# A change to a kernel

A Trainium2 kernel in raw Bass. Each change is traced through the code before it is run; then its result is given, and at the end why.

## The inputs

From the reference program:

~~~python
D_MODEL = 1024
BATCH = 1
SEQ = 256
DEPTH = 2
D_MIX = D_MODEL
HG_WIDTH = D_MIX // 2
HG_HEAD_DIM = 128
HG_HEADS = HG_WIDTH // HG_HEAD_DIM
HG_CHUNK = 64
NSA_WIDTH = D_MIX - HG_WIDTH
NSA_HEAD_DIM = 64
NSA_HEADS = NSA_WIDTH // NSA_HEAD_DIM
NSA_KV_GROUPS = 2
NSA_HPG = NSA_HEADS // NSA_KV_GROUPS
CMP_BLOCK = 32
CMP_STRIDE = 16
CMP_HIDDEN = 128
SLC_BLOCK = 64
SLC_TOPK = 16
SLC_LOCAL = 2
WINDOW = 512
Q_BLOCK = 64
N_BUCKETS = 32
MAX_DISTANCE = 128
D_FF = ((8 * D_MODEL // 3 + 255) // 256) * 256
ALPHA = (2.0 * DEPTH) ** 0.25
BETA = (8.0 * DEPTH) ** -0.25
KV_W = NSA_KV_GROUPS * NSA_HEAD_DIM
SPLIT_SIZES = (HG_WIDTH, HG_WIDTH, HG_WIDTH, HG_WIDTH, NSA_WIDTH, KV_W, KV_W, KV_W, KV_W, KV_W, KV_W, 3 * NSA_HEADS)
D_IN = sum(SPLIT_SIZES)
NEG = -1e30
BIG = 1e9
PLE_DIM = 256
Q_BLOCK_2 = 128
EPS = 1e-6
MLA_HEADS = 8
MLA_Q_RANK = 256
MLA_KV_RANK = 128
MLA_NOPE = 64
MLA_ROPE = 32
MLA_V = 64
ROPE_THETA = 10000.0
DIFF_HEADS = 4
DIFF_QK = 64
DIFF_V = 128
def setup_inputs(seed=0):
    out = dict(first_inputs(seed))
    for name, value in second_inputs(seed + 1).items():
        if name != "x":
            out[name + "_2"] = value
    return out
def setup_inputs(seed=0):
    import zlib
    import numpy as np
    out = dict(_drawn_inputs(seed))
    spreads = {}
    factors = {'hg_lb_param': 3.218,
     'hg_norm_w': 8.0,
     'cmp_pos_k': 8.0,
     'cmp_pos_v': 8.0,
     'rel_bias': 6.722,
     'g_q_lora_2': 8.0,
     'g_kv_lora_2': 7.511,
     'g_mla_q_2': 8.0,
     'g_mla_k_2': 8.0,
     'lam_q2_2': 6.424,
     'lam_k2_2': 3.379,
     'g_win_q_2': 7.715,
     'g_win_k_2': 8.0,
     'conv_b_2': 4.36,
     'g_ple_in_2': 5.563}
    for name, (base, spread) in spreads.items():
        noise = np.random.default_rng([zlib.crc32(name.encode()), seed]).standard_normal(out[name].shape)
        drawn = base * np.exp(spread * noise) if base else spread * noise
        out[name] = jnp.asarray(drawn.astype(out[name].dtype))
    for name, factor in factors.items():
        out[name] = (out[name] * factor).astype(out[name].dtype)
    return out
~~~

## The kernel

This version passes the check below. Parts that the changes do not touch are left out, as marked.

~~~python
from contextlib import ExitStack
import numpy as np
import concourse.bass as bass
from concourse import mybir
F32 = mybir.dt.float32
F32R = mybir.dt.float32r
ACT = mybir.ActivationFunctionType
ALU = mybir.AluOpType
AX = mybir.AxisListType
P = 128
S = 256
T = S // P
D = 1024
KT = D // P
FF = 2816
FT = FF // P
L = 2
# ... lines 18 to 20 left out
ALPHA = (2.0 * L) ** 0.25
RING = 7
# ... lines 23 to 43 left out
def ffn_order():
    order = []
    for i in range(FT):
        order += [f"gate{i}", f"up{i}"]
        if LAG <= i < FT - TAIL + LAG:
            order.append(f"down{i - LAG}")
    return order + [f"down{i}" for i in range(FT - TAIL, FT)]
FIRST = 4
def ffn_order1():
    order = [f"first_gate{n}" for n in range(4)] + [f"first_up{n}" for n in range(4)]
    for i in range(FIRST, FT):
        order += [f"gate{i}", f"up{i}", f"down{i - TAIL}"]
    return order + [f"down{i}" for i in range(FT - TAIL, FT)]
UNITS1 += ffn_order1()
N1 = len(UNITS1)
UNITS2 = ([f"c{k}" for k in range(4)] + [f"dq{k}" for k in range(4)] + [f"dk{k}" for k in range(4)]
          + [f"dv{k}" for k in range(4)] + ["uq0", "uq1", "ukv"] + [f"sq{k}" for k in range(4)]
          + [f"skv{k}" for k in range(4)] + [f"gl{i}" for i in range(24)] + [f"br{i}" for i in range(12)]
          + [f"wo{k}" for k in range(8)] + ["pp0", "pp1"] + ffn_order() + [f"pg{k}" for k in range(8)])
N2 = len(UNITS2)
# ... lines 64 to 68 left out
def banks1(layer):
# ... lines 70 to 99 left out
    work("hq1", "cmp", "hq2")
    tick(5)
    out.extend([("os", 2), ("ow", 0)])
    work("hq3")
# ... lines 104 to 107 left out
    work("diag0", "diag1", "cross", "hg1", "level64", "cs0", "cs1", "hg2", "level32", banks=LATE)
    out.append(("ho", 4))
    work("p14", "p15", "level16", "cpt", "level8", "co0", "co1", "level4", "nt0", "nt1", banks=LATE)
    out.append(("hg3", 6))
# ... lines 112 to 115 left out
    work("yt00", "yt01", "yt10", "yt11", "gu4", "ht0", "ht1", *[f"gu{i}" for i in range(FIRST + 1, FT)])
    out.extend([("first_gate0", 0), ("first_gate1", 2), ("first_up0", 1), ("first_up1", 3), ("down0", 0), ("down1", 2)])
    return out
def banks2():
# ... lines 120 to 133 left out
    for i in range(ITEMS + 2):
# ... lines 135 to 146 left out
        if i < 24:
            work(f"gl{i}")
# ... lines 149 to 153 left out
    work("yt00", "yt01", "yt10", "yt11", *[f"gu{i}" for i in range(FT)])
# ... lines 155 to 158 left out
PARTS = [(0, 0, 512), (0, 512, 512), (1, 0, 512), (1, 512, 256), (1, 768, 256)]
def place(units):
    return {u: i for i, u in enumerate(units)}
class Layer:
    def __init__(self, block, reg):
        self.block, self.reg = block, reg
        self.index = block * L + reg
class Count:
    def __init__(self, sem, per_layer, before=0):
        self.sem, self.per, self.before = sem, per_layer, before
        self.seen = [0, 0]
    def __call__(self, at, n):
        base = self.before + (L * self.per[0] if at.block else 0)
        if self.per[at.block] == 0:
            return self.sem, base + n
        return self.sem, at.reg * self.per[at.block] + (base + n)
# ... lines 175 to 199 left out
PER_LAYER = dict(
    act_step=(10, 13), dve_step=(37, 89), pool_step=(0, 2),
    x_hi=(10, 20), x_ready=(8, 6), mean=(4, 0), rstd=(4, 0), y_part=(4, 0),
# ... lines 203 to 207 left out
    z_ready=(16, 24), p_ready=(16, 24), p_used=(14, 20), no_ready=(1, 0),
    gate_silu=(20, 22), h_hi=(22, 22), h_lo=(22, 22),
    pe_rounded=(0, 1), pe_split=(0, 1), ple_rstd=(0, 1), e_ready=(0, 1), gains_ready=(0, 1), lam_sums=(0, 1), lam_exp=(0, 1),
    x_rstd=(0, 6), y_ready=(0, 12), c_rstd=(0, 1), cn_ready=(0, 1),
    head_sq=(0, 4), head_ms=(0, 4), head_rstd=(0, 4), head_ready=(0, 4),
    qk_act=(0, 1), qk_dve=(0, 1), mla_squared=(0, 2), mla_ms=(0, 2), mla_rstd=(0, 2), mla_scaled=(0, 2),
    mla_roped=(0, 1), od_squared=(0, 1), od_rstd=(0, 1), sink_in=(0, 1), sink_exp=(0, 1), o3_ready=(0, 1),
# ... lines 215 to 221 stand in the diff
PARAM1 = dict(lbp=(0, 8), layer=(8, 1), gnorm=(9, 1), pos=(10, 32), w2k=(42, 64), w2v=(106, 64))
N_PARAM1 = 170
PARAM2 = dict(g_lora=(0, 3), g_dq=(3, 1), g_dk=(4, 1), g_sq=(5, 1), g_sk=(6, 1), g_do=(7, 1), conv=(8, 66),
              conv_b=(74, 22), g_mla=(96, 192), sink=(288, 8), lam_q=(296, 128), lam_k=(424, 128), lam_init=(552, 2))
N_PARAM2 = 554
def program(nc, stream, x_in, consts_in, onehot_in, rb_in, param1_in, rows1_in,
            pos_in, freq_in, band_in, param2_in, rows2_in, pe_in, out):
    ctx = ExitStack()
    base_units = [0, L * N1]
    n_units = [N1, N2]
    total_units = L * (N1 + N2)
    with ctx:
# ... lines 234 to 243 left out
        def sem(name):
            return ctx.enter_context(nc.semaphore(name))
        bank = [ctx.enter_context(nc.psum_tensor(f"bank{b}", [P, 512], F32)) for b in range(8)]
        raw = sb("raw", [P, RING, UNIT])
        w_hi = sb("w_hi", [P, RING, UNIT], F32R)
        w_lo = sb("w_lo", [P, RING, UNIT], F32R)
        W_LINE = (top[0] - 4 * RING * UNIT) % 512
# ... lines 251 to 328 left out
        gl = sb("gl", [P, 24, S])
        z_at = top[0]
        z2 = sb("z2", [P, 4, 512])
        sq2 = sb("sq2", [P, T, 512])
# ... lines 333 to 383 left out
            a, n = PARAM2[name]
            return param2[:, a:a + n]
        ident = const("ident")
        banks = Banks([sem(f"bank_full{b}") for b in range(8)], [sem(f"bank_free{b}") for b in range(8)],
                      [banks1(l) for l in range(L)] + [banks2() for l in range(L)])
        raw_full = [sem(f"raw_full{i}") for i in range(RING)]
# ... lines 390 to 403 stand in the diff
        POOL_SETUP = 6
        params_loaded = Count(sem("params_loaded"), (16, 0))
        hv_stored = Count(sem("hv_stored"), (16, 0))
        hv_loaded = [Count(sem(f"hv_loaded{i}"), (16 * (3 if i == 1 else 2), 0)) for i in range(3)]
        params2_loaded = Count(sem("params2_loaded"), (0, 16), 16)
        embedding_loaded = Count(sem("embedding_loaded"), (0, 16))
        norm_rows_loaded = Count(sem("norm_rows_loaded"), (32, 0))
        gain_loaded = Count(sem("gain_loaded"), (0, 64))
        def params(at):
            return params_loaded(at, 16)
        def last_parts(at):
            b = [bank[2], bank[3], bank[banks.bank(at, "zt00")]]
            return [(b[n][:, 0:width], c0, width) for n, (_, c0, width) in enumerate(PARTS[2:])]
        def x_begun(at, t):
            if at.index == 0:
                return x_ready(at, 0)
            return x_ready(at, 0 if t else -2 if at.index <= L else -1)
# ... lines 421 to 462 left out
            if n % 2:
                ins = eng.tensor_copy(target, source)
            else:
                ins = eng.activation(target, source, ACT.Copy)
            ins.then_inc(*banks.frees(at, f"mt{n}"))
        neg_max, sums2 = small2[:, 0:48], small2[:, 48:96]
# ... lines 469 to 477 stand in the diff
                self.block = 0
            def start(self, at):
                self.at, self.n = at, 0
            def __call__(self, ins):
                self.n += 1
                ins.then_inc(self.count.sem, 1)
                self.eng.wait_ge(*self.count(self.at, self.n))
# ... lines 485 to 488 left out
        def _(sp):
            def stream_unit(u, i):
                return sp.dma_start(raw[:, i, :], stream[u].rearrange("a p n -> (a p) n")).then_inc(raw_full[i], 16)
            def load_x(t):
                sp.dma_start(x[:, t, :], x_in[t * P:(t + 1) * P]).then_inc(x_in_sem[t], 16)
            load_x(0)
            sp.dma_start(ident, consts_in[:, 0:P]).then_inc(ident_in_sem, 16)
            for i in range(RING):
                stream_unit(slice(i, i + 1), i)
                if i == 0:
                    sp.dma_start(onehot[:], onehot_in).then_inc(small_in, 16)
                    sp.dma_start(rb[:], rb_in).then_inc(small_in, 16)
                elif i == 1:
# ... lines 502 to 509 stand in the diff
            unit_after(0)
            unit_after(1)
            sp.wait_ge(rev_stored, 16)
            for (c0, n, first) in ((0, P, 2 * P - 1), (P, S, P - 1)):
                sp.dma_start(bias[:, :, c0:c0 + n], bass.AP(rev_dram.tensor, first, [[383, P], [P * 384, NH], [1, n]])
                             ).then_inc(bias_loaded, 16)
            for i in range(2, RING):
                unit_after(i)
            sp.dma_start(param2[:], param2_in[0]).then_inc(params2_loaded.sem, 16)
            sp.dma_start(pos_i[:], pos_in).then_inc(pos_loaded, 16)
            sp.dma_start(freq[:], freq_in).then_inc(pos_loaded, 16)
# ... lines 521 to 528 stand in the diff
                sp.wait_ge(*c["ple_done"](last, n + 1))
                sp.dma_start(out[t * P:(t + 1) * P, c0:c0 + cn], x[:, t, c0:c0 + cn]).then_inc(stored, 16)
            sp.wait_ge(stored, 16 * len(PARTS))
            sp.wait_ge(params2_loaded.sem, 16 + 16 * L)
        class Splitter:
            def __init__(self, eng, part):
                self.eng, self.part = eng, part
            def start(self, at):
                self.at, self.next = at, RING - 1 if at.index else 0
            def upto(self, end):
                for u in range(self.next, end):
                    i = u % RING
                    if self.part == "hi":
                        self.eng.wait_ge(*unit_landed(self.at, u))
                        self.eng.wait_ge(*unit_begun(self.at, u - RING + 2))
                        self.eng.activation(w_hi[:, i, :], raw[:, i, :], ACT.Copy).then_inc(hi_done.sem, 1)
# ... lines 545 to 552 stand in the diff
        def unit_landed(at, u):
            rounds = base_units[at.block] // RING + u // RING + 1
            return raw_full[u % RING], at.reg * (16 * (n_units[at.block] // RING)) + 16 * rounds
        @block.tensor
        def _(pe):
            def use_unit(at, u):
                pe.wait_ge(*lo_taken(at, u))
            def feature_major(at, u, target, hi, lo, kts, begin=True, w0=0, k0=0, rounded=None, split=None):
                if begin:
                    use_unit(at, u)
                i = u % RING
                for n in range(0, kts, 4):
                    if rounded:
                        rounded(n // 4)
                    for k, (a, b) in enumerate(((w_hi, hi), (w_lo, hi), (w_hi, lo))):
                        if k == 2 and split:
                            split(n // 4)
                        for kt in range(n, n + 4):
                            mm = pe.matmul(target, a[:, i, w0 + kt * P:w0 + (kt + 1) * P], b[:, k0 + kt, :],
                                           start=kt + k == 0, stop=k == 2 and kt == kts - 1)
                            if begin and kt + k == 0:
                                mm.then_inc(unit_begun.sem, 1)
                return mm
            def token_major(at, u, targets, hi, lo, kt0, kts, width, first, last, tiles=range(T), begins=True,
# ... lines 577 to 579 left out
                i, ends, begun = u % RING, [], not begins
                for t in tiles:
                    for k, (a, b) in enumerate(((hi, w_hi), (hi, w_lo), (lo, w_hi))):
# ... lines 583 to 586 left out
                        for j in range(kts):
                            for (target, c0, cn) in targets[t]:
# ... lines 589 to 592 left out
                                if not begun:
                                    mm.then_inc(unit_begun.sem, 1)
# ... lines 595 to 625 left out
            def feed_forward(at, uid, hidden_hi, hidden_lo, yt_first):
# ... lines 627 to 632 left out
                for i in range(FT):
# ... lines 634 to 640 left out
                    if LAG <= i < FT - TAIL + LAG:
# ... lines 642 to 646 left out
                        token_major(at, uid[f"down{k}"], wide(0), hidden_hi, hidden_lo, k % TAIL, 1, D, k == 0, False,
                                    split=lambda: pe.wait_ge(*c["h_lo"](at, k + 1)))
                assert (FT - TAIL) % TAIL == 2
                last_down(at, uid, hidden_hi, hidden_lo)
            def last_down(at, uid, hidden_hi, hidden_lo):
                for t in range(T):
                    for n, k in enumerate(range(FT - TAIL, FT)):
                        pe.wait_ge(*c["h_hi"](at, k + 1))
                        ends = token_major(at, uid[f"down{k}"], wide(0), hidden_hi, hidden_lo, k % TAIL, 1, D, False,
                                           k == FT - 1, [t], (n == 0) == (t == 0),
                                           lambda: pe.wait_ge(*c["h_lo"](at, k + 1)))
                    ends[0].then_inc(*banks.fills(at, f"down{t}"))
            def first_block(at):
                uid = place(UNITS1)
                def x_turned(t):
                    tile_turned(at, "xt", t, x, lambda h: pe.wait_ge(*x_ready(at, 2 * t + h - 3)))
# ... lines 663 to 695 left out
                def hidden(kv, half):
# ... lines 697 to 703 left out
                    for j in range(8):
                        w = slice(j * P, (j + 1) * P)
                        for k, a in enumerate((w_hi, w_lo)):
                            mm = pe.matmul(b[:, 0:64], a[:, u % RING, w],
                                           blocks_hl[:, kv, half * 8 + j].rearrange("p two n -> p (two n)"),
                                           start=half + j + k == 0, stop=half == 1 and j == 7 and k == 1)
                            if j + k == 0:
                                mm.then_inc(unit_begun.sem, 1)
# ... lines 712 to 849 left out
                projections(["hq2"])
                nsa_tick(5)
                projections(["hq3"])
# ... lines 853 to 857 left out
                pe.wait_ge(*banks.read(at, "hq3"))
# ... lines 859 to 863 left out
                projections(["hg1"])
# ... lines 865 to 882 left out
                projections(["hg2"])
# ... lines 884 to 908 left out
                projections(["hg3"])
                pe.wait_ge(*banks.free(at, "mix0"))
                pe.wait_ge(*x_hi(at, 5))
                token_major(at, uid["wo4"], wide(0), n_t_hi, n_t_lo, 0, 1, D, True, False, [0],
# ... lines 913 to 916 left out
                token_major(at, uid["wo4"], wide(0), n_t_hi, n_t_lo, 0, 1, D, True, False, [1], False)
# ... lines 918 to 937 left out
                for t in range(T):
                    tile_turned(at, "yt", t, x, lambda h: pe.wait_ge(*x_ready(at, 2 * t + h + 1)))
# ... lines 940 to 950 left out
                for i in range(FIRST, FT):
# ... lines 952 to 965 left out
                    token_major(at, uid[f"down{k}"], wide(0), hs_hi, hs_lo, k % TAIL, 1, D, k == 0, False,
                                split=lambda: pe.wait_ge(*c["h_lo"](at, k + 1)))
                last_down(at, uid, hs_hi, hs_lo)
            def second_block(at):
# ... lines 970 to 1025 left out
                for t in range(T):
                    pe.wait_ge(*banks.free(at, f"ukv{t}"))
                    token_split(at, [uid["ukv"]], t, wide(0), c_t_hi, c_t_lo, 2, 1, D, True, True
                                ).then_inc(*banks.fills(at, f"ukv{t}"))
# ... lines 1030 to 1103 left out
                for i in range(ITEMS + 3):
# ... lines 1105 to 1122 left out
                    if i < 24:
                        pe.wait_ge(*banks.free(at, f"gl{i}"))
                        feature_major(at, uid[f"gl{i}"], bank[banks.bank(at, f"gl{i}")][:, 0:S], x_t_hi, x_t_lo, KT
                                      ).then_inc(*banks.fills(at, f"gl{i}"))
# ... lines 1127 to 1163 left out
                if at.reg + 1 == L:
# ... lines 1165 to 1174 left out
                for t in range(T):
# ... lines 1176 to 1179 left out
                    else:
                        for part in parts:
                            for k in range(4, 8):
                                end = token_major(at, uid[f"pg{k}"], [[], [part]], x_t_hi, x_t_lo, k, 1, D,
                                                  False, k == 7, [1], False)
                            end[0].then_inc(pg_part, 1)
            for l in range(L):
                first_block(Layer(0, l))
            for l in range(L):
                second_block(Layer(1, l))
        @block.scalar
        def _(act):
            step = Step(act, c["act_step"])
            split = Splitter(act, "hi")
            def load_params(at):
                if at.index:
                    act.wait_ge(*x_ready(at, 0))
                act.dma_start(param1[:], param1_in[at.reg]).then_inc(params_loaded.sem, 16)
            def load_norm_rows(at, which):
                act.wait_ge(*(x_ready(at, 4) if which else c["no_ready"](at, 1)))
# ... lines 1200 to 1232 left out
            def first_block(at):
# ... lines 1234 to 1406 left out
                for t in range(T):
# ... lines 1408 to 1410 left out
                    act.nop().then_inc(*banks.frees(at, f"first_gate{t}"))
# ... lines 1412 to 1418 left out
                for i in range(FIRST, FT):
# ... lines 1420 to 1433 left out
                    if i >= TAIL:
                        act.wait_ge(*unit_begun(at, uid[f"down{i - TAIL}"] + 2))
# ... lines 1436 to 1450 left out
            def load_embedding(at):
                act.wait_ge(*banks.full(at, "omla"))
                act.dma_start(pe_t[:], pe_in[at.reg]).then_inc(embedding_loaded.sem, 16)
# ... lines 1454 to 1456 left out
            def rms_square(at, which, t):
                act.wait_ge(*(x_ready(at, 2 * which - 1 + t) if which else x_begun(at, t)))
# ... lines 1459 to 1497 left out
            def second_block(at):
# ... lines 1499 to 1555 left out
                for i in range(ITEMS + 2):
                    if i < ITEMS:
# ... lines 1558 to 1565 left out
                        if i >= MLA:
                            act.wait_ge(*c["p_ready"](at, i + 1))
                            act.nop().then_inc(*banks.frees(at, f"s{i}"))
# ... lines 1569 to 1630 left out
                for i in range(FT):
# ... lines 1632 to 1637 left out
                    if i >= TAIL:
                        act.wait_ge(*unit_begun(at, uid[f"down{i - TAIL}"] + 2))
                    act.activation(hs2_hi[:, i % TAIL, :], hs2[:, i % 2, :], ACT.Copy).then_inc(c["h_hi"].sem, 1)
                act.wait_ge(*c["conv_ready"](at, FT))
                act.dma_start(param2[:], param2_in[at.reg + 1]).then_inc(params2_loaded.sem, 16)
# ... lines 1643 to 1672 left out
                else:
                    for n in range(2, len(PARTS)):
                        _, c0, n_c = PARTS[n]
# ... lines 1676 to 1685 left out
        def _(dve):
# ... lines 1687 to 1710 left out
            def rest_of_bank(at, name, hi_count, hi, target):
                dve.wait_ge(*x_hi(at, hi_count))
                dve.tensor_tensor(target, bank[banks.bank(at, name)][:].rearrange("p (k s) -> p k s", s=S),
                                  hi.bitcast(F32), ALU.subtract).then_inc(*banks.frees(at, name))
# ... lines 1715 to 1724 left out
            def layer_norm(at, which, sums, t, between=None, later=None):
# ... lines 1726 to 1749 left out
                for h in range(2):
                    cols = slice(h * 512, h * 512 + 512)
                    dve.scalar_tensor_tensor(x[:, t, cols], y1[:, t, cols], stat[:, 8 + t:9 + t], rows1[:, 1, cols],
                                             ALU.mult, ALU.add).then_inc(x_ready.sem, 1)
            def first_block(at):
# ... lines 1755 to 1757 left out
                if at.index == 0:
# ... lines 1759 to 1762 left out
                    dve.nop().then_inc(*banks.frees(at, "rev"))
                    split.upto(1)
                    rest_of_half(at, "xt", 0, 0, 0)
                    split.upto(2)
                    rest_of_half(at, "xt", 0, 1, 0)
                    rest_of_tile(at, "xt", 1, 0)
                    split.upto(4)
# ... lines 1770 to 1775 left out
                dve.tensor_tensor(lbc[:, 20:24], a0, m, ALU.subtract)
                dve.tensor_tensor(lbc[:, 24:28], a1, m, ALU.subtract).then_inc(c["lb_diff"].sem, 1)
# ... lines 1778 to 1794 left out
                step(dve.tensor_tensor(lb, lb, lbc[:, 20:24], ALU.subtract))
# ... lines 1796 to 1799 left out
                step(dve.tensor_tensor(omlz, oml, zero, ALU.subtract))
                dve.nop().then_inc(c["bounds"].sem, 1)
# ... lines 1802 to 1808 left out
                def decays(n):
# ... lines 1810 to 1813 left out
                    if n == 0:
                        v = e.rearrange("p (h t s) -> p h t s", h=HD, t=T)
                        b = log_f[:].rearrange("p h (t s) -> p h t s", t=T)
                        dve.tensor_tensor(v[:, :, 0, :], b[:, :, 0, P - 1:P].broadcast_to([P, HD, P]), b[:, :, 0, :],
                                          ALU.subtract)
                        dve.tensor_copy(v[:, :, 1, :], b[:, :, 1, :]).then_inc(c["decay_in"].sem, 1)
                    else:
# ... lines 1821 to 1824 left out
                        dve.tensor_tensor(v[:, :, 0, :], ref, b[:, :, 0, :], ALU.subtract)
                        dve.tensor_tensor(v[:, :, 1, :], b[:, :, 1, :], ref, ALU.subtract
                                          ).then_inc(c["decay_in"].sem, 1)
                def decayed_q(n):
# ... lines 1829 to 1832 left out
                    if n == 0:
                        dve.wait_ge(*banks.read(at, "hq3"))
# ... lines 1835 to 1860 left out
                def item_scores(i):
# ... lines 1862 to 1872 left out
                    dve.nop().then_inc(*banks.frees(at, f"s{i}"))
# ... lines 1874 to 1887 left out
                dve.tensor_tensor(blocks_lo, blocks[:], blocks_hi.bitcast(F32), ALU.subtract
# ... lines 1889 to 1906 left out
                dve.scalar_tensor_tensor(log_f[:], log_f[:], 0.0, t1[:], ALU.min, ALU.subtract
                                         ).then_inc(c["sig_in"].sem, 1)
                dve.wait_ge(*c["sig_in"](at, 1))
                dve.nop().then_inc(c["sig_in"].sem, 1)
# ... lines 1911 to 1957 left out
                split.ahead(uid["hq2"])
# ... lines 1959 to 1965 left out
                split.ahead(uid["hq3"])
                items(6)
                dve.wait_ge(*c["sig"](at, 2))
                dve.nop().then_inc(c["decay_in"].sem, 1)
# ... lines 1970 to 1979 left out
                split.ahead(uid["hg1"])
# ... lines 1981 to 1986 left out
                for g in range(2):
                    dve.wait_ge(*banks.full(at, f"cs{g}"))
                    dve.scalar_tensor_tensor(zc[:].rearrange("p (t g m) -> p t g m", t=T, g=2)[:, :, g, :],
                                             bank[banks.bank(at, f"cs{g}")][:, 0:P].rearrange("p (t m) -> p t m", t=T),
                                             -1.0, bias_c[:, :, 4 * g:4 * g + 4, :].rearrange("p t h n -> p t (h n)"),
                                             ALU.mult, ALU.subtract).then_inc(*banks.frees(at, f"cs{g}"))
# ... lines 1993 to 1996 left out
                dve.tensor_tensor(zc3, zc3, mc.unsqueeze(2).broadcast_to([P, 16, 16]), ALU.subtract
# ... lines 1998 to 2040 left out
                dve.nop().then_inc(c["no_ready"].sem, 1)
# ... lines 2042 to 2047 left out
                split.ahead(uid["wo4"])
# ... lines 2049 to 2064 left out
                for i in range(2):
                    dve.wait_ge(*c["ho_hi"](at, i + 1))
                    dve.tensor_tensor(o_t_lo[:, 2 * i:2 * i + 2, :], t1[:, 2 * i:2 * i + 2, :],
                                      o_t_hi[:, 2 * i:2 * i + 2, :].bitcast(F32), ALU.subtract).then_inc(c["ho_lo"].sem, 1)
# ... lines 2069 to 2080 left out
                for i in range(FIRST):
                    b = bank[banks.bank(at, f"ht{i // 2}")]
                    dve.wait_ge(*c["h_hi"](at, i // 2 * 2 + 2))
                    dve.tensor_tensor(hs_lo[:, i, :], b[:, i % 2 * S:(i % 2 + 1) * S], hs_hi[:, i, :].bitcast(F32), ALU.subtract
                                      ).then_inc(c["h_lo"].sem, 1)
                    if i % 2:
                        dve.wait_ge(*c["h_lo"](at, i + 1))
                        dve.nop().then_inc(*banks.frees(at, f"ht{i // 2}"))
                for i in range(FIRST, FT):
# ... lines 2090 to 2101 left out
                    dve.tensor_tensor(hs_lo[:, i % TAIL, :], hs[:, i % 2, :], hs_hi[:, i % TAIL, :].bitcast(F32), ALU.subtract
                                      ).then_inc(c["h_lo"].sem, 1)
                split.ahead(uid[f"down{FT - TAIL}"])
                if at.index == 0:
                    after = Layer(0, 1)
                    layer_norm(at, 1, "down", 0)
                    layer_norm(at, 1, "down", 1, lambda: rest_of_tile(after, "xt", 0, 0))
                    split.ahead(uid[f"down{FT - 3}"])
                    rest_of_tile(after, "xt", 1, 0)
                else:
                    after = Layer(1, 0)
                    layer_norm(at, 1, "down", 0)
                    layer_norm(at, 1, "down", 1, lambda: rms_apply(after, 0, 0), lambda: rest_of_tile(after, "xt", 0, 0))
                    split.ahead(uid[f"down{FT - 3}"])
                    rms_apply(after, 0, 1)
                    rest_of_tile(after, "xt", 1, 0)
                split.ahead(N1 - 1)
# ... lines 2119 to 2126 left out
            def rest_gained(at, name, hi_count, hi, target, gain, kts=2):
                dve.wait_ge(*x_hi(at, hi_count))
                for k in range(kts):
                    ins = dve.scalar_tensor_tensor(target[:, k, :], bank[banks.bank(at, name)][:, k * S:(k + 1) * S],
                                                   gain(k), hi[:, k, :].bitcast(F32), ALU.mult, ALU.subtract)
                ins.then_inc(*banks.frees(at, name))
            def rest_of_embedding(at):
                dve.wait_ge(*c["pe_rounded"](at, 1))
                dve.tensor_tensor(pe_lo[:], pe_t[:], pe_hi[:].bitcast(F32), ALU.subtract).then_inc(c["pe_split"].sem, 1)
            def head_means(at, n, heads):
                dve.wait_ge(*c["head_sq"](at, n))
                dve.tensor_reduce(head_ms[:, 0:T * heads].rearrange("p (t h) -> p t h", t=T),
                                  sq2[:, :, 0:64 * heads].rearrange("p t (h d) -> p t h d", d=64), AX.X, ALU.add
                                  ).then_inc(c["head_ms"].sem, 1)
            def head_scale(at, name, n, heads, b0, target):
# ... lines 2142 to 2149 left out
                dve.nop().then_inc(*banks.frees(at, name))
# ... lines 2151 to 2160 left out
            def second_block(at):
# ... lines 2162 to 2180 left out
                dve.nop().then_inc(*banks.frees(at, "c"))
                dve.wait_ge(*c["lam_exp"](at, 1))
                step(dve.tensor_tensor(lam[:, 2:3], lam[:, 1:2], lam[:, 0:1], ALU.subtract))
                step(dve.tensor_tensor(lam[:, 2:3], lam[:, 2:3], par2("lam_init")[:, 0:1], ALU.subtract))
# ... lines 2185 to 2208 left out
                split.ahead(uid["ukv"])
# ... lines 2210 to 2236 left out
                def rope(t):
# ... lines 2238 to 2247 left out
                    dve.tensor_tensor(x1, x1, a2, ALU.subtract)
                    return dve.tensor_tensor(x2, x2, a1, ALU.add)
                for i in range(ITEMS + 2):
# ... lines 2251 to 2276 left out
                    if i == 11:
# ... lines 2278 to 2281 left out
                        weighted(lambda t: sq2[:, t, :], 2, r.rearrange("p (h t) -> p h t", t=T), 4
                                 ).then_inc(*banks.frees(at, "od1"))
                    if i == 13:
                        dve.wait_ge(*banks.read(at, "od1"))
                        od = o3[:, :, 512:1024]
                        step(dve.tensor_tensor(od, od, sq2[:], ALU.add))
                        step(dve.tensor_tensor(sq2[:], od, od, ALU.mult))
                        dve.tensor_reduce(od_ms.rearrange("p (t h) -> p t h", t=T),
                                          sq2[:].rearrange("p t (h d) -> p t h d", d=P), AX.X, ALU.add
                                          ).then_inc(c["od_squared"].sem, 1)
                    if i == 17:
# ... lines 2293 to 2296 left out
                        dve.nop().then_inc(c["od_scaled"].sem, 1)
# ... lines 2298 to 2312 left out
                    if i == 0:
                        split.upto(uid["gl2"] + 1)
                    elif 2 <= i < 24:
                        split.ahead(uid[f"gl{i}"] - 2)
# ... lines 2317 to 2322 left out
                dve.nop().then_inc(*banks.frees(at, "omla"))
# ... lines 2324 to 2329 left out
                def rest_of_merged(m):
                    dve.wait_ge(*c["merge_hi"](at, m + 1))
                    dve.tensor_tensor(x_t_lo[:, m, :], merged[:, m % 2, :], x_t_hi[:, m, :].bitcast(F32), ALU.subtract
                                      ).then_inc(c["merge_lo"].sem, 1)
                for m in range(8):
# ... lines 2335 to 2339 left out
                    for b in range(3):
# ... lines 2341 to 2343 left out
                        dve.tensor_tensor(target, bank[banks.bank(at, f"br{i}")][:, 0:S], gl[:, 3 * m + BRANCHES[b], :], ALU.mult
# ... lines 2345 to 2354 left out
                split.ahead(uid["wo4"])
                def add_to_x(name, which, t):
# ... lines 2357 to 2360 left out
                    ins.then_inc(x_ready.sem, 1)
                    dve.wait_ge(*x_ready(at, 2 * which + t + 1))
                    dve.nop().then_inc(*banks.frees(at, f"{name}{t}"))
# ... lines 2364 to 2374 left out
                for i in range(FT):
# ... lines 2376 to 2398 left out
                    dve.wait_ge(*c["h_hi"](at, i + 1))
                    dve.tensor_tensor(hs2_lo[:, i % TAIL, :], hs2[:, i % 2, :], hs2_hi[:, i % TAIL, :].bitcast(F32), ALU.subtract
                                      ).then_inc(c["h_lo"].sem, 1)
                split.ahead(uid[f"down{FT - TAIL}"])
                add_to_x("down", 1, 0)
                rms_apply(at, 2, 0)
# ... lines 2405 to 2410 stand in the diff
                def embedding_added(n):
                    t, h = n // 2, n % 2
                    dve.wait_ge(*c["ple_sig"](at, n + 1))
                    if h:
                        dve.nop().then_inc(*banks.frees(at, f"pg{t}"))
                    v, g = x[:, t, h * 512:h * 512 + 512], ple[:, h, :]
                    step(dve.tensor_tensor(g, g, e[:, t, h * 512:h * 512 + 512], ALU.mult))
                    dve.tensor_tensor(v, v, g, ALU.add).then_inc(c["ple_done"].sem, 1)
                    if h:
                        dve.wait_ge(*c["ple_done"](at, n + 1))
                        dve.nop().then_inc(x_ready.sem, 1)
                embedding_added(0)
                embedding_added(1)
                if at.reg + 1 < L:
                    after = Layer(1, at.reg + 1)
                    rms_apply(after, 0, 0)
                    split.upto(N2 + 4)
# ... lines 2428 to 2431 left out
                    split.ahead(N2 - 1)
                    rest_of_tile(after, "xt", 1, 0)
                else:
                    for n in range(2, len(PARTS)):
                        _, c0, n_c = PARTS[n]
# ... lines 2437 to 2440 left out
                if at.reg + 1 < L:
                    step.end("dve_step")
            for l in range(L):
                first_block(Layer(0, l))
            for l in range(L):
                second_block(Layer(1, l))
# ... lines 2447 to 2456 stand in the diff
                        pool.wait_ge(*c["decay_in"](at, 1))
                    if n >= 2:
                        pool.wait_ge(*banks.full(at, HG_STEPS[n - 2]))
                    e = decay_e[:, n % 2, :]
                    if n == 0:
                        pool.tensor_tensor(k_e[:, 0, 0:512].rearrange("p (h s) -> p h s", h=HD), hk[:, :, 0:P],
                                           e.rearrange("p (h s) -> p h s", h=HD)[:, :, 0:P], ALU.mult
                                           ).then_inc(c["k_decay"].sem, 1)
                    else:
                        s = LEVELS[n - 1]
                        k, v = (a.rearrange("p (n two s) -> p n two s", two=2, s=s)
# ... lines 2468 to 2520 stand in the diff
                i.then_inc(setup_pool, 1)
            for t in range(T):
                pool.wait_ge(x_in_sem[t], 16)
                pool.nop().then_inc(x_ready.sem, 2)
            for l in range(L):
                first_block(Layer(0, l))
            for l in range(L):
# ... lines 2528 to 2531 left out
def rows(w, kts):
# ... lines 2533 to 2535 left out
    for i in range(0, k // P, kts):
        part = tiles[i:i + kts]
        part = part.transpose(1, 0, 2).reshape(P, -1)
        out.append(np.concatenate([part, np.zeros((P, UNIT - part.shape[1]), np.float32)], axis=1))
    return np.stack(out)
def ffn_units(gate, up, down, order):
    tiles = dict(gate=columns(gate), up=columns(up), down=rows(down, 1),
# ... lines 2543 to 2545 left out
def stream_first(a, l):
# ... lines 2547 to 2551 left out
    tiles = dict(wo=rows(a["w_out"][l], 1), hi=rows(v, 2), hg=columns(g), hf=columns(f), hq=columns(q), nq=columns(nq[:, pair]), w1k=w1["k"], w1v=w1["v"],
# ... lines 2553 to 2559 left out
    assert out.shape[0] == N1, out.shape
    return out
def stream_second(a, l):
    w = a["w_in_2"][l]
    pair = [h * 64 + d for j in range(4) for h in (j, 4 + j) for d in range(64)]
    latents, dq, dk, dv, sq, skv, gl = np.split(w, [416, 928, 1440, 1952, 2464, 2720], axis=1)
    by_tile = columns(gl).reshape(3, 8, P, UNIT).transpose(1, 0, 2, 3).reshape(24, P, UNIT)
# ... lines 2567 to 2572 left out
    assert out.shape[0] == N2, out.shape
    return out
def params_second(a):
    def tiles(name, n):
        return a[name].reshape(L, n, P).transpose(0, 2, 1)
    def twice(name):
        return np.concatenate([a[name]] * 2, axis=1)[:, :, None]
    def everywhere(v):
        return np.broadcast_to(v[:, None, :], (L, P, v.shape[1]))
    conv = a["conv_w_2"].reshape(L, 3, FT, P).transpose(0, 3, 2, 1).reshape(L, P, 3 * FT)
    lam_init = np.array([0.8 - 0.6 * np.exp(-0.3 * l) for l in range(L)])
    parts = [tiles("g_q_lora_2", 2),
             tiles("g_kv_lora_2", 1), twice("g_diff_q_2"), twice("g_diff_k_2"), twice("g_win_q_2"), twice("g_win_k_2"),
             a["g_diff_out_2"][:, :, None], conv, tiles("conv_b_2", FT), everywhere(a["g_mla_q_2"]),
# ... lines 2587 to 2611 left out
def kernel(**inputs):
# ... lines 2613 to 2616 left out
    stream = np.concatenate([stream_first(a, l) for l in range(L)] + [stream_second(a, l) for l in range(L)]
                            + [np.zeros((RING, P, UNIT), np.float32)])
    lbp = a["hg_lb_param"].reshape(L, HD, P).transpose(2, 0, 1).reshape(P, L * HD)
    cmp_pos = np.concatenate([a[f"cmp_pos_{kv}"].reshape(L, 16, P).transpose(0, 2, 1) for kv in "kv"], axis=2)
    param1 = np.concatenate([np.stack([lbp] * L), np.stack([np.full((P, 1), float(l), np.float32) for l in range(L)]),
                             a["hg_norm_w"].reshape(L, P, 1), cmp_pos, a["cmp_w2_k"], a["cmp_w2_v"]], axis=2)
# ... lines 2623 to 2629 left out
    pe = a["p_2"][:, 0].transpose(0, 2, 1).reshape(L, 2, P, S).transpose(0, 2, 1, 3)
    rows2 = np.stack([a["g_mix_2"], a["g_ffn_2"], a["g_ple_2"], a["g_ple_in_2"]], axis=1)
    arrays = dict(stream=stream, x_in=a["x"][0], consts=consts, onehot=onehot, rb=rb,
# ... lines 2633 to 2645 left out
~~~

## The check

Each version is built for the chip and then run in the instruction-level simulator with its race detector on. The run must end, and the outputs must be finite and agree with the reference within bounds. A version can fail by a data race, a semaphore race, a deadlock, NaN or inf, wrong values, a read of memory that it has not written, or a refusal by the build. The simulator fills memory that was never written with NaN and refuses most reads of bytes that still belong to an earlier tile.

## Change 1, to the kernel above

~~~diff
--- before.py
+++ after.py
@@ -215,7 +215,7 @@
     od_scaled=(0, 1), gate_sig=(0, 8), merge_ready=(0, 8), merge_hi=(0, 8), merge_lo=(0, 8), conv_ready=(0, 22),
     ple_sig=(0, 4), ple_done=(0, 4),
 )
-LO = [("dve", 0, 5), ("dve", 1, 5), ("pool", 0, 2), ("dve", 2, 5), ("dve", 3, 5), ("pool", 1, 2), ("dve", 4, 5)]
+LO = [("dve", i, RING) for i in range(RING)]
 MASK_AT = [128 + sum(P // s for s in LEVELS[:n]) for n in range(len(LEVELS) - 1)] + [0]
 CONSTS = dict(ident=(0, 128), valid=(254, 32), own_head=(286, 8))
 N_CONST = 294
@@ -390,14 +390,13 @@
         ident_in_sem, consts_in_sem, small_in, rev_stored, bias_loaded, stored, pg_part = [
             sem(n) for n in ("ident_loaded", "consts_loaded", "tables_loaded", "rev_stored", "bias_loaded", "stored", "pg_part")]
         x_in_sem = [sem(f"x_loaded{t}") for t in range(T)]
-        before = dict(unit_begun=RING, x_ready=4, lo_dve=RING - 2, lo_pool=3)
+        before = dict(unit_begun=RING, x_ready=4)
         c = {}
         for name, per in PER_LAYER.items():
             c[name] = Count(sem(name), per, before.get(name, 0))
         unit_begun = Count(sem("unit_begun"), (N1, N2), RING)
         hi_done = Count(sem("hi_done"), (N1, N2))
-        lo_dve = Count(sem("lo_dve"), (N1 // RING * 5, N2 // RING * 5), 5)
-        lo_pool = Count(sem("lo_pool"), (N1 // RING * 2, N2 // RING * 2), 2)
+        lo_dve = Count(sem("lo_dve"), (N1, N2), RING)
         x_hi, x_ready = c["x_hi"], c["x_ready"]
         setup_dve, setup_pool, rms_done = sem("setup_dve"), sem("setup_pool"), sem("rms_done")
         pos_loaded, table_dve, table_act = sem("positions_loaded"), sem("table_dve"), sem("table_act")
@@ -469,9 +468,7 @@
         sink_part, head_ms, od_ms, lam, mla_ms = (small2[:, 96:112], small2[:, 112:128], small2[:, 128:136],
                                                   small2[:, 136:140], small2[:, 144:176])
         def lo_taken(at, u):
-            engine, rank, per_round = LO[u % RING]
-            count = lo_pool if engine == "pool" else lo_dve
-            return count(at, u // RING * per_round + rank + 1)
+            return lo_dve(at, u + 1)
         class Step:
             def __init__(self, eng, count):
                 self.eng, self.count, self.n = eng, count, 0
@@ -502,8 +499,8 @@
                     load_x(1)
             sp.dma_start(consts[:, P:N_CONST], consts_in[:, P:N_CONST]).then_inc(consts_in_sem, 16)
             def unit_after(i):
-                engine, rank, per_round = LO[i]
-                sp.wait_ge((lo_pool if engine == "pool" else lo_dve).sem, per_round + rank + 1)
+                _, rank, per_round = LO[i]
+                sp.wait_ge(lo_dve.sem, per_round + rank + 1)
                 stream_unit(slice(RING + i, RING + i + 1), i)
             sp.wait_ge(setup_dve, 1)
             sp.dma_start(rev_dram.rearrange("h (r j) n -> (h r) j n", j=8), rev[:].unsqueeze(1).broadcast_to([P, 8, 384])).then_inc(rev_stored, 16)
@@ -521,8 +518,8 @@
             sp.dma_start(dist_w[:], band_in).then_inc(pos_loaded, 16)
             with sp.Fori(2, total_units // RING) as r:
                 for i in range(RING):
-                    engine, rank, per_round = LO[i]
-                    sp.wait_ge((lo_pool if engine == "pool" else lo_dve).sem, r * per_round + (rank + 1))
+                    _, rank, per_round = LO[i]
+                    sp.wait_ge(lo_dve.sem, r * per_round + (rank + 1))
                     stream_unit(bass.ds(r * RING + i, 1), i)
             last = Layer(1, L - 1)
             for n, (t, c0, cn) in enumerate(PARTS):
@@ -545,8 +542,7 @@
                     elif LO[i][0] == self.part:
                         self.eng.wait_ge(*hi_done(self.at, u + 1))
                         self.eng.tensor_tensor(w_lo[:, i, :], raw[:, i, :], w_hi[:, i, :].bitcast(F32),
-                                               ALU.subtract).then_inc(
-                            (lo_pool if self.part == "pool" else lo_dve).sem, 1)
+                                               ALU.subtract).then_inc(lo_dve.sem, 1)
                 self.next = max(self.next, end)
             def ahead(self, u):
                 self.upto(u + RING)
@@ -2405,6 +2401,7 @@
                 add_to_x("down", 1, 1)
                 rest_of_tile(at, "zt", 0, 16)
                 rms_apply(at, 2, 1)
+                split.ahead(uid[f"down{FT - 3}"])
                 rest_of_tile(at, "zt", 1, 16)
                 dve.wait_ge(*c["e_ready"](at, 1))
                 split.upto(N2 + 3 if at.reg + 1 < L else N2)
@@ -2447,10 +2444,8 @@
         @block.gpsimd
         def _(pool):
             step = Step(pool, c["pool_step"])
-            split = Splitter(pool, "pool")
             def first_block(at):
                 uid = place(UNITS1)
-                split.start(at)
                 def decayed_k(n):
                     pool.wait_ge(*c["decay"](at, n + 1))
                     if n == 0:
@@ -2468,53 +2463,33 @@
                                 for a in (hk[:].rearrange("p h s -> p (h s)"), e))
                         pool.tensor_tensor(k_e[:, n % 2, :].rearrange("p (n s) -> p n s", s=s), k[:, :, 0, :], v[:, :, 0, :],
                                            ALU.mult).then_inc(c["k_decay"].sem, 1)
-                for u in range(0, uid["hq2"] + 1):
-                    split.ahead(u)
-                split.ahead(uid["hq3"])
                 decayed_k(0)
                 decayed_k(1)
-                split.ahead(uid["hg1"])
                 decayed_k(2)
-                split.ahead(uid["hg2"])
                 decayed_k(3)
                 decayed_k(4)
                 decayed_k(5)
                 decayed_k(6)
-                split.ahead(uid["hg3"])
                 decayed_k(7)
-                for u in range(uid["wo4"], N1):
-                    split.ahead(u)
             def second_block(at):
                 uid = place(UNITS2)
-                split.start(at)
                 step.start(at)
-                for u in range(0, uid["ukv"] + 1):
-                    split.ahead(u)
                 pool.wait_ge(*c["qk_act"](at, 1))
                 pool.tensor_tensor(mla_sq[:, 0], qk[:, 0], qk[:, 0], ALU.mult).then_inc(c["mla_squared"].sem, 1)
-                split.ahead(uid["sq0"])
-                split.ahead(uid["sq1"])
                 pool.wait_ge(*c["qk_dve"](at, 1))
                 pool.tensor_tensor(mla_sq[:, 1], qk[:, 1], qk[:, 1], ALU.mult).then_inc(c["mla_squared"].sem, 1)
-                for u in range(uid["sq2"], uid["gl2"]):
-                    split.ahead(u)
-                for t in range(T):
-                    split.ahead(uid[f"gl{2 + 2 * t}"])
+                for t in range(T):
                     pool.wait_ge(*c["mla_rstd"](at, t + 1))
                     step(pool.tensor_tensor(qk[:, t], qk[:, t], mla_ms[:, 16 * t:16 * t + 16].unsqueeze(2)
                                             .broadcast_to([P, 16, 96]), ALU.mult))
-                    split.ahead(uid[f"gl{3 + 2 * t}"])
                     v = qk[:, t].rearrange("p (a n) d -> p a n d", a=2)
                     pool.tensor_tensor(v, v, par2("g_mla").rearrange("p (a d) -> p a d", a=2).unsqueeze(2)
                                        .broadcast_to([P, 2, 8, 96]), ALU.mult).then_inc(c["mla_scaled"].sem, 1)
-                for u in range(uid["gl6"], N2):
-                    split.upto(min(u + RING, N2 if at.reg + 1 == L else N2 + RING))
                 step.end("pool_step")
             for b in range(8):
                 pool.nop().then_inc(banks.free_sem[b], 1)
             pool.nop().then_inc(unit_begun.sem, RING)
-            pool.nop().then_inc(lo_dve.sem, 5)
-            pool.nop().then_inc(lo_pool.sem, 2)
+            pool.nop().then_inc(lo_dve.sem, RING)
             ins = [pool.memset(ones[:], 1.0), pool.memset(mean_ones[:], 1.0 / P), pool.memset(eps5[:], 1e-5),
                    pool.memset(eps6[:], 1e-6), pool.memset(blocks[:], 0.0), pool.memset(bias_c[:], -NEG)]
             for i in ins:
~~~

### Trace

1. Hunks in order.
 - `LO` becomes `("dve", i, RING)` for all seven slots; slots 2 and 5 leave GpSimd.
 - `before` loses two keys. `lo_dve` becomes `Count(..., (N1, N2), RING)`, and `lo_pool` goes.
 - `lo_taken` returns `lo_dve(at, u + 1)`.
 - `unit_after` and the `Fori` wait on `lo_dve` with the new ranks.
 - The splitter's low half increments `lo_dve` only.
 - DVE gains `split.ahead(uid[f"down{FT - 3}"])` before the second `zt` remainder.
 - GpSimd loses its splitter and every `split` call.
 - The initial nop gives `lo_dve` RING, and the `lo_pool` nop goes.

2. Do the counts agree? The nop gives 7, and DVE adds one per unit in stream order. `lo_taken` for unit 0 waits for 7+0+1 = 8, which needs the nop and unit 0. In layer (1,1), unit u waits for N2 + 7 + 2·N1 + u + 1, and the increments through that unit number 2·N1+N2+u+1 above the 7. They agree.

3. Raw refill: `unit_after(i)` waits `per_round + rank + 1` = 8+i, so unit i has been taken, and unit 7+i then lands in slot i. In the loop, r=2, i=2 waits 14+3 = 17: units 0..9 are taken, and unit 16 replaces unit 9 in slot 2. A middle trip, r=10, i=5, waits 76: unit 68 is taken before unit 75 lands. At the last r the same formula names the unit seven back. Both the high and low reads of `raw` precede the increment, because the low half waits `hi_done(self.at, u + 1)`.

4. Can `w_lo` be overwritten while TensorE reads it? The low half of u waits for the high half, and ACT waits `unit_begun(self.at, u - RING + 2)` first. That value is u+2 against an initial 7, so for u=9 it is 11: units 0..3 have begun. Unit 2, which shared slot 2, was issued before unit 3 began, and the tensor engine page of the Trainium skill says matmuls start and complete in program order. The slot is therefore free. Slots 2 and 5 get exactly the chain the other slots have.

5. Is any unit skipped or repeated across layers? `start` sets `next` to 6 after layer 0. First-block DVE ends with `split.ahead(N1 - 1)`, which is `upto(N1+6)`: units through N1+5, the next layer's unit 5. Second block, non-last layer: `upto(N2 + 3)`, `N2 + 4`, then `ahead(N2 - 1)` to N2+6. The last layer stops at N2. All seven slots are covered, because `LO[i][0] == self.part` is now true for every i.

6. N2 by hand: c 0–3, dq 4–7, dk 8–11, dv 12–15, uq0 16, uq1 17, ukv 18, sq 19–22, skv 23–26, gl 27–50, br 51–62, wo 63–70, pp 71–72, FFN 73–138, pg 139–146. N2 = 147 = 21·7. The assertion on `(FT - TAIL) % TAIL` and first-block `down{i - TAIL}` from i=4 give TAIL = 4, so down18..21 are 135..138.

7. Could DVE now hand over a slot-2 or slot-5 unit too late for TensorE? Lateness is new only if such a unit opens a DVE batch; otherwise an earlier DVE unit in the same batch already stopped TensorE there. At the start, `upto(2)` is followed by `upto(4)`, with unit 2 opening the batch. Between them stand `xt` remainders, which need transposes and ACT rounding. Later units do not feed those, so the batch is reached.

8. The `gl` loop: i=0 gives `upto(30)`, opening at unit 25 (slot 4) after `ahead(ukv)` = `upto(25)`, if the unseen lines between add no call. i=2 gives `upto(34)`; i=3 adds unit 34; i=12 adds unit 43; i=23 adds unit 54. Unit 31+i is `gl{i+4}` while those exist, prepared about four ticks before TensorE's `if i < 24` uses it. Its high half needs unit 25+i, `gl{i-2}`, begun two ticks earlier. The added slots have the same slack.

9. The tail of the second block: `ahead(135)` reaches unit 141. Unit 142 (slot 2, `pg3`) would open the last batch, after the second `zt` remainder. If TensorE needs `pg3` before turning `zt` tile 1, DVE would wait on that tile's bank while TensorE waits on unit 142. The printed `for k in range(4, 8)` suggests a split at `pg4`. The added `ahead(136)` is `upto(143)`, exactly unit 142, and stands before that remainder. It waits for 136 begun. In `last_down`, `(n == 0) == (t == 0)` begins 136 in tile 1, and `add_to_x("down", 1, 1)` has already followed that tile's result. TensorE therefore does not hold it up.

10. Does taking 142 need ACT work that waits on the second `zt` remainder? The ACT lines here are left out. Nothing printed shows ACT behind that remainder. The position also follows `rms_apply(at, 2, 1)`.

11. Next, `upto(150)` now includes unit 149 (slot 2), whose high half needs unit 143, `pg4`, begun. DVE takes 143 first in that batch, and tile 0 and tile 1 remainders are both done, so `pg4` can begin. ACT must issue high 149 before anything needing `ple_done`; those lines are left out. The DVE call named exactly that bound before and after the change.

12. Does an `ahead(u)` with u mod 7 in {3, 6} now wait on its own unit? First block: the last four downs are N1-4..N1-1 and N1 is taken as a multiple of 7, as the passing counts needed. `ahead(down18)` ends at unit N1+2, slot 2, needing down18 begun. That call follows every `hs_lo` and `h_lo` increment, and TensorE starts down18 in tile 0 without the layer norm that follows. It closes. `ahead(wo4)` may likewise need wo4's first matmul; TensorE waits `banks.free(at, "mix0")` and `x_hi(at, 5)` for it. The bank's earlier releases and the middle of UNITS1 are left out, so hq2, hq3, hg1 and wo4 cannot be fully closed.

13. What ordering left GpSimd with the removed waits? `decayed_k` still waits `decay`, `decay_in` for n=0, and bank fulls from n=2. The squares wait `qk_act` and `qk_dve`. The scaling waits `mla_rstd`. The `par2("g_mla")` read comes after `qk_dve`; DVE's `lam` step earlier in its block already reads `param2`, so the load is ordered through it. `step.end("pool_step")` still counts two steps.

14. Legality: the new DVE subtractions are the same `tensor_tensor` on SBUF tiles with equal partitions. Memory does not grow. The two instructions writing one `lo_dve` semaphore, the nop and DVE, are both required for every wait above 7.

15. Weighing: counts, ring reuse and layer boundaries close. The main remaining fault would be a deadlock from DVE's coarser in-order placement in the hidden middle of the first block. The riskiest new access is DVE's write of slots 2 and 5 in `w_lo`, closed by `self.eng.wait_ge(*hi_done(self.at, u + 1))` behind the ACT `unit_begun` wait. The riskiest placement, unit 142, is met by the added `ahead`. The forecast is a pass, with a hang as the alternative.

Verdict before the run: it passes the check (chance of passing: 75 in 100).

### Result

The version passed the check. It also gave the right result on a Trainium2 chip.

## Why change 1 passed

A near version deadlocked:

~~~text
DeadlockException: Deadlock detected!
simulate(): machine quiescent with 27 timeline(s) still parked — deadlock:
  core 0 I-15479: parked on SemWait { wait: SyncWait { sync_type: semaphore, id: 105, ant_name: Some("bank_full5"), wait_mode: sem_ge_imm, wait_value: Some(76), wait_reg: None }, receive_overhead_ns: 8 }
  core 0 I-19000: parked on SemWait { wait: SyncWait { sync_type: semaphore, id: 135, ant_name: Some("x_hi"), wait_mode: sem_ge_imm, wait_value: Some(39), wait_reg: None }, receive_overhead_ns: 7 }
[cut]
~~~

From that version to this one:

~~~diff
--- before.py
+++ after.py
@@ -2402,4 +2402,5 @@
                 rest_of_tile(at, "zt", 0, 16)
                 rms_apply(at, 2, 1)
+                split.ahead(uid[f"down{FT - 3}"])
                 rest_of_tile(at, "zt", 1, 16)
                 dve.wait_ge(*c["e_ready"](at, 1))
~~~

The weak place is `rest_of_tile(at, "zt", 1, 16)` on DVE. With GpSimd's per-unit `split.upto` loop gone, DVE alone writes the low half of every slot. N2 = 147, so `pg3` is unit 142, slot 2, formerly GpSimd's. `split.ahead(uid[f"down{FT - 4}"])`, printed with TAIL = 4 as `split.ahead(uid[f"down{FT - TAIL}"])`, is `upto(142)` and stops at unit 141. The next printed call, `split.upto(N2 + 3 ...)`, stands behind the second `zt` remainder.

The near version lacks only `split.ahead(uid[f"down{FT - 3}"])`. Its message shows `x_hi` parked at 39. The base for the second block is 2·10 = 20, so this is `x_hi(at, 19)` of its first layer: by the calls with 16, the first half of `zt` tile 1, where DVE waits in `rest_of_tile`. The wait on `bank_full5` at 76 is likely ACT's, for that bank's fill. TensorE likely stands at `use_unit` for 142; the message is cut and those lines are left out.

The added call is `upto(143)`, exactly unit 142, before that wait. Its high half needs unit 136 begun, which `last_down` does in tile 1, before `add_to_x("down", 1, 1)` can finish. The rule comes from the code: an engine's in-order stream must not place a unit behind a wait that needs it. The version passed in the simulator and on the chip.

The trace in hindsight. The forecast was right. Step 9 decided it: unit 142, the wait on `zt` tile 1, and the added `upto(143)`.

Step 8 is false in "The added slots have the same slack": unit 30 is 2 mod 7, opens the batch at i=2, and is `gl3`, one tick ahead of use, not four.

Step 9's split at `pg4` and steps 10 and 11 on ACT rested on left-out lines. Step 12 left hq2, hq3, hg1 and wo4 open, and step 13 inferred the `param2` ordering from unprinted `qk_dve` lines. The pass settles that none of these hangs or races in the run, and the near version's deadlock supports step 9's account of TensorE.

To carry over. When work for some ring slots moves from one engine to another that takes slots in batches, compute the last unit of each batch and check that no wait between two batches depends on the next unit.
